# Re-aligning the overlay region, the offset weight-slot buffers and two single-use high-part weight buffers in SBUF

A Trainium2 kernel in raw Bass, reviewed for correctness before it was run.

## The reference

~~~python
import jax, jax.numpy as jnp
from jax import lax
import numpy as np
D_MODEL = 1024
BATCH = 1
SEQ = 512
DEPTH = 2
CHUNK = 64
N_EVEN = (DEPTH + 1) // 2
N_ODD = DEPTH // 2
LRU_WIDTH = 512
LRU_BLOCKS = 8
LRU_BLOCK = LRU_WIDTH // LRU_BLOCKS
LRU_CONV = 4
LRU_C = 8.0
SB_HEADS = 8
SB_HEAD_DIM = 64
SB_WIDTH = SB_HEADS * SB_HEAD_DIM
SB_QBLOCK = 128
EVEN_IN = 2 * LRU_WIDTH + 3 * SB_WIDTH
EVEN_MIX = LRU_WIDTH + SB_WIDTH
SW_HEADS = 16
SW_KV_HEADS = 4
SW_GROUPS = SW_HEADS // SW_KV_HEADS
SW_HEAD_DIM = 64
SW_WINDOW = 128
SW_WINDOW_CHUNKS = SW_WINDOW // CHUNK
ODD_IN = (SW_HEADS + 2 * SW_KV_HEADS) * SW_HEAD_DIM
ROPE_THETA = 10000.0
D_FF = 2816
FFN_CONV = 3
RMS_EPS = 1e-6
kernel_name = "hybrid_rglru_stickbreak_swa_convffn"
def rms_norm(x, g):
    xf = x.astype(jnp.float32)
    y = xf * lax.rsqrt(jnp.mean(xf * xf, axis=-1, keepdims=True) + RMS_EPS) * g.astype(jnp.float32)
    return y.astype(x.dtype)
def causal_dwconv(x, w, b):
    K = w.shape[0]
    S = x.shape[1]
    xp = jnp.pad(x, ((0, 0), (K - 1, 0), (0, 0)))
    y = xp[:, 0:S] * w[0]
    for k in range(1, K):
        y = y + xp[:, k:k + S] * w[k]
    return y + b
def rope(x, pos):
    half = x.shape[-1] // 2
    inv = ROPE_THETA ** (-jnp.arange(half, dtype=jnp.float32) / half)
    ang = pos.astype(jnp.float32)[..., None] * inv
    cos = jnp.cos(ang)[:, :, None, :]
    sin = jnp.sin(ang)[:, :, None, :]
    xf = x.astype(jnp.float32)
    x1, x2 = xf[..., :half], xf[..., half:]
    return jnp.concatenate([x1 * cos - x2 * sin, x2 * cos + x1 * sin], axis=-1).astype(x.dtype)
def rglru(x, w_a, b_a, w_x, b_x, lam):
    B, S, W = x.shape
    xf = x.astype(jnp.float32)
    xb = xf.reshape(B, S, LRU_BLOCKS, LRU_BLOCK)
    r = jax.nn.sigmoid(jnp.einsum('bsnc,ncd->bsnd', xb, w_a.astype(jnp.float32)) + b_a).reshape(B, S, W)
    i = jax.nn.sigmoid(jnp.einsum('bsnc,ncd->bsnd', xb, w_x.astype(jnp.float32)) + b_x).reshape(B, S, W)
    log_a = -LRU_C * r * jax.nn.softplus(-lam.astype(jnp.float32))
    a = jnp.exp(log_a)
    u = jnp.sqrt(-jnp.expm1(2.0 * log_a)) * (i * xf)
    def combine(left, right):
        a1, b1 = left
        a2, b2 = right
        return a1 * a2, a2 * b1 + b2
    _, h = lax.associative_scan(combine, (a, u), axis=1)
    return h.astype(x.dtype)
def stick_breaking(q, k, v):
    B, S, _ = q.shape
    q = q.reshape(B, S, SB_HEADS, SB_HEAD_DIM).transpose(0, 2, 1, 3)
    k = k.reshape(B, S, SB_HEADS, SB_HEAD_DIM).transpose(0, 2, 1, 3)
    v = v.reshape(B, S, SB_HEADS, SB_HEAD_DIM).transpose(0, 2, 1, 3)
    nqb = S // SB_QBLOCK
    qb = q.reshape(B, SB_HEADS, nqb, SB_QBLOCK, SB_HEAD_DIM).transpose(2, 0, 1, 3, 4)
    starts = jnp.arange(nqb, dtype=jnp.int32) * SB_QBLOCK
    key_pos = jnp.arange(S, dtype=jnp.int32)
    scale = SB_HEAD_DIM ** -0.5
    def one_block(args):
        q_blk, start = args
        z = jnp.einsum('bhqd,bhsd->bhqs', q_blk, k).astype(jnp.float32) * scale
        t = start + jnp.arange(SB_QBLOCK, dtype=jnp.int32)
        mask = key_pos[None, :] < t[:, None]
        sp = jnp.where(mask, jax.nn.softplus(z), 0.0)
        log_w = jax.nn.log_sigmoid(z) - (lax.cumsum(sp, axis=3, reverse=True) - sp)
        w = jnp.where(mask, jnp.exp(log_w), 0.0)
        return jnp.einsum('bhqs,bhsd->bhqd', w.astype(v.dtype), v)
    o = lax.map(one_block, (qb, starts))
    return o.transpose(1, 0, 3, 2, 4).reshape(B, S, SB_WIDTH)
def even_mixer(h, w_in, conv_w, conv_b, w_a, b_a, w_x, b_x, lam, w_out):
    u = h @ w_in
    o1 = LRU_WIDTH
    o2 = o1 + LRU_WIDTH
    o3 = o2 + SB_WIDTH
    o4 = o3 + SB_WIDTH
    xr, gr, q, k, v = u[..., :o1], u[..., o1:o2], u[..., o2:o3], u[..., o3:o4], u[..., o4:]
    xr = causal_dwconv(xr, conv_w, conv_b)
    y_a = rglru(xr, w_a, b_a, w_x, b_x, lam) * jax.nn.gelu(gr, approximate=True)
    y_b = stick_breaking(q, k, v)
    return jnp.concatenate([y_a, y_b], axis=-1) @ w_out
def odd_mixer(h, positions, w_qkv, sinks, w_o):
    B, S, _ = h.shape
    nc = S // CHUNK
    u = h @ w_qkv
    nq = SW_HEADS * SW_HEAD_DIM
    nk = SW_KV_HEADS * SW_HEAD_DIM
    q = rope(u[..., :nq].reshape(B, S, SW_HEADS, SW_HEAD_DIM), positions)
    k = rope(u[..., nq:nq + nk].reshape(B, S, SW_KV_HEADS, SW_HEAD_DIM), positions)
    v = u[..., nq + nk:].reshape(B, S, SW_KV_HEADS, SW_HEAD_DIM)
    q = q.reshape(B, nc, CHUNK, SW_KV_HEADS, SW_GROUPS, SW_HEAD_DIM)
    k = k.reshape(B, nc, CHUNK, SW_KV_HEADS, SW_HEAD_DIM)
    v = v.reshape(B, nc, CHUNK, SW_KV_HEADS, SW_HEAD_DIM)
    pad = SW_WINDOW_CHUNKS - 1
    kp = jnp.pad(k, ((0, 0), (pad, 0), (0, 0), (0, 0), (0, 0)))
    vp = jnp.pad(v, ((0, 0), (pad, 0), (0, 0), (0, 0), (0, 0)))
    k_band = jnp.concatenate([kp[:, i:i + nc] for i in range(SW_WINDOW_CHUNKS)], axis=2)
    v_band = jnp.concatenate([vp[:, i:i + nc] for i in range(SW_WINDOW_CHUNKS)], axis=2)
    scores = jnp.einsum('bcqkgd,bcskd->bckgqs', q, k_band).astype(jnp.float32) * (SW_HEAD_DIM ** -0.5)
    band_chunk = jnp.arange(nc)[:, None] - pad + jnp.arange(SW_WINDOW_CHUNKS)[None, :]
    valid = jnp.repeat(band_chunk >= 0, CHUNK, axis=1)
    scores = jnp.where(valid[None, :, None, None, None, :], scores, jnp.finfo(jnp.float32).min)
    sink = sinks.astype(jnp.float32).reshape(SW_KV_HEADS, SW_GROUPS)[None, None, :, :, None, None]
    sink = jnp.broadcast_to(sink, scores.shape[:-1] + (1,))
    p = jax.nn.softmax(jnp.concatenate([scores, sink], axis=-1), axis=-1)[..., :-1]
    o = jnp.einsum('bckgqs,bcskd->bcqkgd', p.astype(v.dtype), v_band)
    return o.reshape(B, S, nq) @ w_o
def conv_ffn(h, w_up, conv_w, conv_b, w_down):
    u = causal_dwconv(h @ w_up, conv_w, conv_b)
    g, val = u[..., :D_FF], u[..., D_FF:]
    return (jax.nn.gelu(g, approximate=True) * val) @ w_down
def setup_inputs(seed: int = 0) -> dict:
    key = jax.random.key(seed)
    ks = jax.random.split(key, 24)
    f32 = jnp.float32
    def nrm(k, shape, fan_in):
        return jax.random.normal(k, shape, f32) * (fan_in ** -0.5)
    def small(k, shape, s=0.01):
        return jax.random.normal(k, shape, f32) * s
    x = jax.random.normal(ks[0], (BATCH, SEQ, D_MODEL), f32)
    positions = jnp.broadcast_to(jnp.arange(SEQ, dtype=jnp.int32)[None, :], (BATCH, SEQ))
    even_w_in = nrm(ks[1], (N_EVEN, D_MODEL, EVEN_IN), D_MODEL)
    even_conv_w = nrm(ks[2], (N_EVEN, LRU_CONV, LRU_WIDTH), LRU_CONV)
    even_conv_b = small(ks[3], (N_EVEN, LRU_WIDTH))
    lru_w_a = nrm(ks[4], (N_EVEN, LRU_BLOCKS, LRU_BLOCK, LRU_BLOCK), LRU_BLOCK)
    lru_b_a = small(ks[5], (N_EVEN, LRU_BLOCKS, LRU_BLOCK))
    lru_w_x = nrm(ks[6], (N_EVEN, LRU_BLOCKS, LRU_BLOCK, LRU_BLOCK), LRU_BLOCK)
    lru_b_x = small(ks[7], (N_EVEN, LRU_BLOCKS, LRU_BLOCK))
    a_c = jax.random.uniform(ks[8], (N_EVEN, LRU_WIDTH), f32, minval=0.9, maxval=0.999)
    a0 = a_c ** (1.0 / LRU_C)
    lru_lambda = jnp.log(a0) - jnp.log1p(-a0)
    even_w_out = nrm(ks[9], (N_EVEN, EVEN_MIX, D_MODEL), EVEN_MIX)
    odd_w_qkv = nrm(ks[10], (N_ODD, D_MODEL, ODD_IN), D_MODEL)
    odd_sinks = small(ks[11], (N_ODD, SW_HEADS), 0.5)
    odd_w_o = nrm(ks[12], (N_ODD, SW_HEADS * SW_HEAD_DIM, D_MODEL), SW_HEADS * SW_HEAD_DIM)
    ffn_w_up = nrm(ks[13], (DEPTH, D_MODEL, 2 * D_FF), D_MODEL)
    ffn_conv_w = nrm(ks[14], (DEPTH, FFN_CONV, 2 * D_FF), FFN_CONV)
    ffn_conv_b = small(ks[15], (DEPTH, 2 * D_FF))
    ffn_w_down = nrm(ks[16], (DEPTH, D_FF, D_MODEL), D_FF)
    norm_mix_pre = 1.0 + small(ks[17], (DEPTH, D_MODEL), 0.05)
    norm_mix_post = 1.0 + small(ks[18], (DEPTH, D_MODEL), 0.05)
    norm_ffn_pre = 1.0 + small(ks[19], (DEPTH, D_MODEL), 0.05)
    norm_ffn_post = 1.0 + small(ks[20], (DEPTH, D_MODEL), 0.05)
    return {"x": x, "positions": positions,
            "even_w_in": even_w_in, "even_conv_w": even_conv_w, "even_conv_b": even_conv_b,
            "lru_w_a": lru_w_a, "lru_b_a": lru_b_a, "lru_w_x": lru_w_x, "lru_b_x": lru_b_x,
            "lru_lambda": lru_lambda, "even_w_out": even_w_out,
            "odd_w_qkv": odd_w_qkv, "odd_sinks": odd_sinks, "odd_w_o": odd_w_o,
            "ffn_w_up": ffn_w_up, "ffn_conv_w": ffn_conv_w, "ffn_conv_b": ffn_conv_b, "ffn_w_down": ffn_w_down,
            "norm_mix_pre": norm_mix_pre, "norm_mix_post": norm_mix_post,
            "norm_ffn_pre": norm_ffn_pre, "norm_ffn_post": norm_ffn_post}
def reference(x, positions, even_w_in, even_conv_w, even_conv_b, lru_w_a, lru_b_a, lru_w_x, lru_b_x,
              lru_lambda, even_w_out, odd_w_qkv, odd_sinks, odd_w_o, ffn_w_up, ffn_conv_w, ffn_conv_b,
              ffn_w_down, norm_mix_pre, norm_mix_post, norm_ffn_pre, norm_ffn_post):
    for layer in range(DEPTH):
        j = layer // 2
        h = rms_norm(x, norm_mix_pre[layer])
        if layer % 2 == 0:
            m = even_mixer(h, even_w_in[j], even_conv_w[j], even_conv_b[j], lru_w_a[j], lru_b_a[j],
                           lru_w_x[j], lru_b_x[j], lru_lambda[j], even_w_out[j])
        else:
            m = odd_mixer(h, positions, odd_w_qkv[j], odd_sinks[j], odd_w_o[j])
        x = x + rms_norm(m, norm_mix_post[layer])
        h = rms_norm(x, norm_ffn_pre[layer])
        f = conv_ffn(h, ffn_w_up[layer], ffn_conv_w[layer], ffn_conv_b[layer], ffn_w_down[layer])
        x = x + rms_norm(f, norm_ffn_post[layer])
    return x
_drawn_inputs = setup_inputs
def setup_inputs(seed=0):
    import zlib
    import numpy as np
    out = dict(_drawn_inputs(seed))
    spreads = {}
    factors = {'lru_b_a': 38.337, 'lru_b_x': 28.481, 'odd_sinks': 8.0, 'ffn_conv_b': 3.924}
    for name, (base, spread) in spreads.items():
        noise = np.random.default_rng([zlib.crc32(name.encode()), seed]).standard_normal(out[name].shape)
        drawn = base * np.exp(spread * noise) if base else spread * noise
        out[name] = __import__('jax').numpy.asarray(drawn.astype(out[name].dtype))
    for name, factor in factors.items():
        out[name] = (out[name] * factor).astype(out[name].dtype)
    return out
~~~

## The kernel before

This version passed the check below.

Parts that the change does not touch are left out, as marked.

~~~python
from contextlib import ExitStack
import numpy as np
import concourse.bass as bass
from concourse import mybir
F32 = mybir.dt.float32
F32R = mybir.dt.float32r
BF16 = mybir.dt.bfloat16
I32 = mybir.dt.int32
ALU = mybir.AluOpType
ACT = mybir.ActivationFunctionType
AX = mybir.AxisListType
P = 128
T = 512
D = 1024
DT = D // P
TT = T // P
LRU = 512
LT = LRU // P
HD = 64
SB_HEADS = 8
PAIRS = SB_HEADS // 2
F = 2816
FT = F // P
CHUNK = 64
NCH = T // CHUNK
KV = 4
EPS = 1e-6
SCALE = HD ** -0.5
RING = 3
UK = 8
DOWN_K = [(0, 8), (8, 16), (16, FT)]
WIDE_K = [(0, 4), (4, 8), (8, 12), (12, 16), (16, 20), (20, FT)]
WIDE_TAIL = 4
N_IN, N_OUT, N_UP, N_DOWN, N_QKV = 10, 4, FT, 4 * len(DOWN_K), 6
U_IN = 0
U_OUT = [N_IN, 0]
U_UP = [U_OUT[0] + N_OUT, 0]
U_DOWN = [U_UP[0] + N_UP, 0]
U_QKV = U_DOWN[0] + N_DOWN
U_OUT[1] = U_QKV + N_QKV
U_UP[1] = U_OUT[1] + N_OUT
U_DOWN[1] = U_UP[1] + N_UP
N_UNITS = U_DOWN[1] + N_DOWN
G_SHIFT = N_DOWN - 4
HALF = T // 2
N_BOUNDARY = 3
V_CONV = 64
V_CONVB, V_BA, V_BX, V_LAM = V_CONV + 16, V_CONV + 20, V_CONV + 24, V_CONV + 28
V_ROWS0 = V_LAM + 4
V_ROWSF = 4 * 2 * FT
def group_of(u):
    shift = 0
    for layer in range(2):
        if u >= U_DOWN[layer] + N_DOWN:
            shift += G_SHIFT
        elif u >= U_DOWN[layer]:
            return U_DOWN[layer] - shift + (u - U_DOWN[layer]) // len(DOWN_K)
    return u - shift
G_QKV = group_of(U_QKV)
G_OUT1 = group_of(U_OUT[1])
U_V = U_QKV + 2
ROPE_UNITS = [U_QKV + j for j in (0, 1, 3, 4, 5)]
U_LAST_OUT = U_OUT[1] + 3
U_OUT_END = U_OUT[0] + N_OUT - 1
OWN_SLOT = U_UP + [U_LAST_OUT, U_OUT_END]
SW_STEPS = 2 * KV
SHIFTED = {2, 7, U_UP[0] + 1, U_QKV, U_QKV + 1, U_QKV + 2, U_UP[1] + 1, *(U_DOWN[0] + 9 + c for c in range(3))}
SHIFT = 320
SLOT_PAD = 512
HALVED = {U_UP[0], U_UP[0] + 1, U_QKV, U_QKV + 1, U_UP[1], U_UP[1] + 1}
def post_squares(bi):
    return 8 * bi
def post_sums(bi):
    return (0, 12, 12 + 8)[bi]
def last_square(bi, h):
    return 6 + h if bi == 1 else 4 + 3 * h
def pre_sums(p):
    return (DT - 1) * p
def a_halves(bi):
    return (0, 3, 4)[bi]
def full_tiles(bi):
    return (0, 1, 4)[bi]
def evacuated(g):
    return g + 1 - N_IN if g < G_QKV else g + 1 - N_IN - N_QKV
def slot(u):
    if u in OWN_SLOT:
        return RING + OWN_SLOT.index(u)
    return (u - sum(u > x for x in OWN_SLOT)) % RING
def buffer(u):
    return RING + len(OWN_SLOT) + slot(u) if u in SHIFTED else slot(u)
def slot_before(u):
    return max((v for v in range(u) if slot(v) == slot(u)), default=-1)
def loaded_at(u):
    return 16 * sum(slot(v) == slot(u) for v in range(2, u + 1))
def build(nc, io, out):
    es = ExitStack()
    def sem(name):
        return es.enter_context(nc.semaphore(name))
    base = (nc.sbuf_base + 31) // 32 * 32
    where = [base]
    def at(name, shape, dt, offset):
        return nc.alloc_sbuf_tensor_at(name, shape, dt, offset=offset)
    def size(shape, dt):
        n = 2 if dt == BF16 else 4
        for s in shape[1:]:
            n *= s
        return (n + 31) // 32 * 32
    def begin_at(r):
        where[0] += (r - where[0]) % 512
    def place(name, shape, dt):
        t = at(name, shape, dt, where[0])
        where[0] += size(shape, dt)
        return t
    w_raw, w_lo, w_hi = [], [], []
    for s in range(RING):
        w_lo.append(at(f"w_lo{s}", [P, UK, 2, P], F32R, where[0]))
        w_raw.append(place(f"w_raw{s}", [P, UK, 2, P], F32))
        w_hi.append(place(f"w_hi{s}", [P, UK, 2, P], F32R))
        where[0] += SLOT_PAD
    x_at = where[0]
    x = place("x", [P, DT, T], F32)
    m_at = where[0]
    m = at("m", [P, DT, T], F32, m_at)
    hx_hi = place("hx_hi", [P, DT, T], F32R)
    hx_lo_f32 = at("hx_lo_f32", [P, DT, T], F32, where[0])
    hx_lo = place("hx_lo", [P, DT, T], F32R)
    const = place("const", [P, 2 * P + 2], F32)
    ident, ones = (const[:, P * i:P * i + P] for i in range(2))
    inv_freq, rope_sign = const[:, 2 * P:2 * P + 1], const[:, 2 * P + 1:2 * P + 2]
    nearest = place("nearest", [P, T], F32)
    vec = place("vec", [P, V_ROWS0 + 2 * V_ROWSF], F32)
    nlam = place("nlam", [P, LT], F32)
    plam = place("plam", [P, LT], F32)
    narrow = place("narrow", [P, 10, 8], F32)
    std = place("std", [P, TT], F32)
    rcol = place("rcol", [P, TT], F32)
    sink = place("sink", [P, 8], F32)
    nsink = place("nsink", [P, 8], F32)
    sink_row = place("sink_row", [P, 16], F32)
    rbc = place("rbc", [P, T], F32)
    tables_at = where[0]
    cos_t = place("cos_t", [P, T], F32)
    sin_t = place("sin_t", [P, T], F32)
    sumsq_at = where[0]
    sumsq = place("sumsq", [P, T], F32)
    tmp0 = where[0]
    ug = place("ug", [P, T], F32)
    uv = place("uv", [P, T], F32)
    cg = place("cg", [P, T], F32)
    cv = place("cv", [P, T], F32)
    begin_at(128)
    g0 = where[0]
    big0 = g0 + 320
    g_hi = place("g_hi", [P, FT, T], F32R)
    g_lo = place("g_lo", [P, FT, T], F32R)
    where[0] += big0 - g0
    assert where[0] <= nc.sbuf_usable_end, (where[0], nc.sbuf_usable_end)
    sq = [at(f"sq{b}", [P, T], F32, tmp0 + (0, 2, 3)[b] * T * 4) for b in range(3)]
    class big:
        at_ = big0
    def inbig(name, shape, dt):
        t = at(name, shape, dt, big.at_)
        big.at_ += size(shape, dt)
        assert big.at_ <= where[0], name
        return t
    SPAN = sum(T - P * j for j in range(TT))
    ROWS_AT = {3: 0, 2: T, 0: 2 * T - P, 1: 2 * T}
    KEYS_AT = {j: ROWS_AT[TT - 1 - j] for j in range(TT)}
    yb_hi = inbig("yb_hi", [P, LT, T], F32R)
    yb_lo = inbig("yb_lo", [P, LT, T], F32R)
    v0 = inbig("v0", [P, TT, LRU], F32)
    q_at = big.at_
    qT = inbig("qT", [P, LT, T], F32)
    K_AT = [big.at_, sumsq_at, tmp0 + 2 * T * 4, tmp0 + 3 * T * 4]
    kT = [inbig("kT0", [P, T], F32), sumsq] + [at(f"kT{2 + i}", [P, T], F32, tmp0 + (2 + i) * T * 4) for i in range(2)]
    sig = [inbig(f"sig{e}", [P, 2 * SPAN], F32) for e in range(2)]
    keep, taken = ([t[:, SPAN * i:SPAN * i + SPAN] for t in sig] for i in range(2))
    w_keys = keep
    warm = at("warm", [P, HALF], F32, big0)
    lru0 = big.at_
    xc = inbig("xc", [P, LT, T], F32)
    ya_hi = at("ya_hi", [P, LT, T], F32R, big.at_)
    lru_a = at("lru_a", [P, LT, T], F32, big.at_)
    lru_r = inbig("lru_r", [P, LT, T], F32)
    ya_lo = at("ya_lo", [P, LT, T], F32R, big.at_)
    lru_i = inbig("lru_i", [P, LT, T], F32)
    gr = at("gr", [P, LT, T], F32, big.at_)
    xc_sw = at("xc_sw", [P, LT, T], F32, big.at_)
    lru_th = inbig("lru_th", [P, LT, T], F32)
    pos_i = at("pos_i", [P, T], I32, big.at_)
    assert big.at_ + T * 4 <= nc.sbuf_usable_end
    gate_w = at("gate_w", [P, 2, LT, P], F32, tables_at)
    ang, turns, angc = (at(n, [P, T], F32, big0 + (24 + i) * T * 4) for i, n in enumerate(("ang", "turns", "angc")))
    for layer in range(2):
        own_at = big0 + (1 + layer) * DT * T * 4
        w_lo.append(at(f"w_lo_x{layer}", [P, UK, 2, P], F32R, own_at))
        w_raw.append(at(f"w_raw_x{layer}", [P, UK, 2, P], F32, own_at))
        w_hi.append(at(f"w_hi_x{layer}", [P, UK, 2, P], F32R, own_at + DT * T * 4))
    shifted = []
    for s in range(RING):
        a = base + s * (2 * UK * 2 * P * 4 + SLOT_PAD) + SHIFT
        shifted.append((at(f"w_lo_s{s}", [P, UK, 2, P], F32R, a), at(f"w_raw_s{s}", [P, UK, 2, P], F32, a),
                        at(f"w_hi_s{s}", [P, UK, 2, P], F32R, a + UK * 2 * P * 4)))
    for slots, t in ((w_lo, hx_lo), (w_raw, hx_lo_f32)):
        for u in (U_LAST_OUT, U_OUT_END):
            assert OWN_SLOT.index(u) == len(slots) - RING
            slots.append(t[:, :, HALF:T].rearrange("p k (b n) -> p k b n", b=2))
    big.at_ = big0
    y_hi = inbig("y_hi", [P, DT, T], F32R)
    y_lo = inbig("y_lo", [P, DT, T], F32R)
    mix0 = big.at_
    big.at_ = mix0
    qr = inbig("qr", [P, KV, NCH, 2, CHUNK], F32)
    kk = at("kk", [P, KV, T], F32, tmp0)
    assert tmp0 + KV * T * 4 <= big0
    v1 = inbig("v1", [P, TT, KV * HD], F32)
    v1s = inbig("v1s", [P, TT, KV * HD], F32)
    rp, rsw = [], []
    for i in range(2):
        if i:
            w_hi.append(at("w_hi_o", [P, UK, 2, P], F32R, big.at_))
        rp.append([inbig(f"rp{i}{b}", [P, T], F32) for b in range(2)])
        rsw.append([inbig(f"rsw{i}{b}", [P, T], F32) for b in range(2)])
    w_hi.append(at("w_hi_e", [P, UK, 2, P], F32R, q_at))
    for lo, raw, hi in shifted:
        w_lo.append(lo)
        w_raw.append(raw)
        w_hi.append(hi)
    prob = [inbig(f"prob{b}", [P, 8, P], F32) for b in range(2)]
    probT = [inbig(f"probT{b}", [P, 8, P], F32) for b in range(2)]
    m_tok = at("m_tok", [P, TT, D], F32, m_at)
    x_tok = at("x_tok", [P, TT, D], F32, x_at)
    x_turn = at("x_turn", [P, TT * D], F32, m_at + TT * D * 4)
    last_gain = at("last_gain", [P, D], F32, tables_at)
    ps = es.enter_context(nc.psum_tensor("ps", [P, 8 * T], F32))
    def bank(b, n=1):
        return ps[:, T * b:T * (b + n)]
    OUT0_BANKS = [6, 0, 4, 2]
    def wide(w):
        return w[:].rearrange("p (k a) b n -> p k (a b n)", a=2)
    def wide_bank(half, t):
        g = group_of(U_DOWN[1])
        if half == 0:
            return bank((group_banks(g), group_banks(g) + 1, 6, 7)[t])
        return bank((group_banks(g + 2), group_banks(g + 2) + 1, turn_bank(0), turn_bank(1))[t])
    def turn_bank(i):
        return group_banks(group_of(U_DOWN[1]) + 1) + i % 2
    def tokens_of(h):
        return slice(HALF * h, HALF * h + HALF)
    def halves(t):
        return t.rearrange("p (h c) -> p h c", h=2)
    def out_tile(u, b0, b):
        if u in HALVED:
            return bank(b0, 2).rearrange("p (h b c) -> p b h c", h=2, b=2)[:, b]
        return halves(bank(b0 + b))
    def group_banks(g):
        if g == G_QKV + N_QKV - 1:
            return 0
        if g >= G_OUT1:
            return (2, 0, 4)[(g - N_IN) % 3]
        if N_IN <= g < N_IN + N_OUT:
            return OUT0_BANKS[g - N_IN]
        return 2 * (g % 3) if g < N_IN else 2 * ((g - N_IN) % 3)
    def out_half_bank(u, h):
        return bank((6, 3)[h] if u == U_LAST_OUT else group_banks(group_of(u)) + h)
    S_BANKS, T_BANK, O_BANK = 4, 6, 7
    def half_bank(n):
        return n if n < 4 else 6 + n % 2
    def norm_bank(p):
        return bank(6 if p else 4)
    def norm_columns(p):
        return bank(7 if p else 5)[:, 0:TT]
    def gate_bank(g):
        return bank((0, 1, 4, 5)[g % 4])
    SB_OUT = 3
    def sb_set(h):
        return 3 * (h % 2)
    warm_ready = sem("warm_ready")
    const_in, nearest_in, vec_in, pos_in, gates_in, sink_in = (sem(n) for n in (
        "const_in", "nearest_in", "vec_in", "pos_in", "gates_in", "sink_in"))
    x_loaded = [sem(f"x_loaded{i}") for i in range(DT)]
    first_in = [sem(f"first_in{n}") for n in range(10)]
    first_hi, first_lo, pregain_in = sem("first_hi"), sem("first_lo"), sem("pregain_in")
    w_loaded = [sem(f"w_loaded{s}") for s in range(RING + len(OWN_SLOT))]
    up_first = sem("up_first")
    w_hi_done, w_lo_done, unit_done, group_evac = (sem(n) for n in (
        "w_hi_done", "w_lo_done", "unit_done", "group_evac"))
    half_mm, half_evac = sem("half_mm"), sem("half_evac")
    hx_hi_done, hx_ready, post_t, x_new, m_first = (sem(n) for n in (
        "hx_hi_done", "hx_ready", "post_t", "x_new", "m_first"))
    sq_done, sum_done, ms_mm, col_mm, log_done, rbc_done, col_log, rcol_done = (sem(n) for n in (
        "sq_done", "sum_done", "ms_mm", "col_mm", "log_done", "rbc_done", "col_log", "rcol_done"))
    psq_done, psum_done, pms_mm, plog_done, prms_done = (sem(n) for n in (
        "psq_done", "psum_done", "pms_mm", "plog_done", "prms_done"))
    ahalf_mm, ahalf_evac = sem("ahalf_mm"), sem("ahalf_evac")
    psq_last = sem("psq_last")
    setup_v, setup_a = sem("setup_v"), sem("setup_a")
    xc_swapped = sem("xc_swapped")
    xc_center, xc_tap, gate_mm, gate_act, lru_act, lru_dve = (sem(n) for n in (
        "xc_center", "xc_tap", "gate_mm", "gate_act", "lru_act", "lru_dve"))
    y_hi_done, y_ready = sem("y_hi_done"), sem("y_ready")
    ya_hi_done, ya_ready, yb_hi_done, yb_ready = (sem(n) for n in ("ya_hi_done", "ya_ready", "yb_hi_done", "yb_ready"))
    z_mm, sig_done, left_done, w_done, w_turned, w_copied, av_mm, lru_sq = (sem(n) for n in (
        "z_mm", "sig_done", "left_done", "w_done", "w_turned", "w_copied", "av_mm", "lru_sq"))
    scaled, center, tapped, gelu_done, prod_done, g_hi_done, g_ready = (sem(n) for n in (
        "scaled", "center", "tapped", "gelu_done", "prod_done", "g_hi_done", "g_ready"))
    rope_sw = [[sem(f"rope_swapped{i}{b}") for b in range(2)] for i in range(2)]
    rope_raw, rope_tables, rope_cos, rope_mul, rope_done, v_shift, v_raw = (sem(n) for n in (
        "rope_raw", "rope_tables", "rope_cos", "rope_mul", "rope_done", "v_shift", "v_raw"))
    k_copied, sinkm_done = sem("k_copied"), sem("sinkm_done")
    s_mm, smax_done, negm_done, p_done, ex_done, sw_step, pn_done, pt_mm, pt_copied, o_mm = (sem(n) for n in (
        "s_mm", "smax_done", "negm_done", "p_done", "ex_done", "sw_step", "pn_done", "pt_mm", "pt_copied", "o_mm"))
    last_gain_in, x_turned, x_tok_in, mtok_mm, mtok_sq, mtok_done = (sem(n) for n in (
        "last_gain_in", "x_turned", "x_tok_in", "mtok_mm", "mtok_sq", "mtok_done"))
    tok_sum, tok_std, tok_rms, out_done, stored = (sem(n) for n in ("tok_sum", "tok_std", "tok_rms", "out_done", "stored"))
    PHASES = [U_IN, U_OUT[0], U_UP[0], U_DOWN[0], U_QKV, U_OUT[1], U_UP[1], U_DOWN[1]]
    FFN_TAPS = V_ROWS0
    def ffn_vec(layer, what, j):
        return FFN_TAPS + V_ROWSF * layer + 2 * FT * what + j
    def gain(which, layer, i):
        c = 16 * which + 8 * layer + i
        return vec[:, c:c + 1]
    def col(c):
        return vec[:, bass.ds(c, 1)] if not isinstance(c, int) else vec[:, c:c + 1]
    def tile_(t, i):
        return t[:, bass.ds(i, 1), :].rearrange("p a t -> p (a t)") if not isinstance(i, int) else t[:, i, :]
    def sw_kw(s, c):
        return HD if s % 2 == 0 and c == 0 else P
    def by_head(t):
        return t.rearrange("p (h c) -> p h c", h=2)
    def y_tokens(t, s):
        kv, hf = s // 2, s % 2
        return t[:, 2 * kv:2 * kv + 2, HALF * hf:HALF * hf + HALF].rearrange("p g (c t) -> p g c t", t=CHUNK)
    def values_out():
        return bank(O_BANK).rearrange("p (c g t) -> p g c t", c=4, g=2)
    def split_at(layer, u):
        return {0: u + 4, 1: None, 2: None}.get(u - U_UP[layer], u + 2)
    block = es.enter_context(nc.Block())
    FIRST_K = [(0, 1), (1, 2), (2, 4), (4, 6), (6, 8)]
    LAST_PIECE = 2 * len(FIRST_K) - 2
    def first_piece(n):
        return n % 2, slice(*FIRST_K[n // 2])
    def piece_signal(n, early, done):
        return done if n >= LAST_PIECE else early
    def piece_wait(engine, n, early, done):
        if n >= LAST_PIECE:
            engine.wait_ge(done, n - LAST_PIECE + 1)
        else:
            engine.wait_ge(early, n + 1)
    def load_piece(engine, n):
        u, ks = first_piece(n)
        engine.dma_start(w_raw[u][:, ks].rearrange("p k b n -> p k (b n)"), io["even_w_in"][4 + 2 * u][:, ks]).then_inc(first_in[n], 16)
    @block.sync
    def _(sp_):
        def slot_free(u, i=None, per=0):
            if i is not None:
                sp_.wait_ge(unit_done, i * per + (u - RING + 1))
            elif slot_before(u) >= 0:
                sp_.wait_ge(unit_done, slot_before(u) + 1)
        def load(u, src, dst=None):
            sp_.dma_start(w_raw[buffer(u)][:] if dst is None else dst, src).then_inc(w_loaded[slot(u)], 16)
        def cols(w, c0):
            return w[c0 // (2 * P)]
        def whole(s, k=UK):
            return w_raw[s][:, 0:k].rearrange("p k b n -> p k (b n)")
        def load_cols(u, w, c0):
            slot_free(u)
            load(u, cols(w, c0), whole(buffer(u)))
        w_in, w_qkv = io["even_w_in"], io["odd_w_qkv"]
        order = [1024, 1536, 2048, 0, 256, 1280, 1792, 2304, 512, 768]
        def load_x(i):
            sp_.dma_start(x[:, i, :], io["x_t"][P * i:P * i + P, :]).then_inc(x_loaded[i], 16)
        load_x(0)
        load_piece(sp_, 0)
        load_piece(sp_, 1)
        load_x(1)
        load_piece(sp_, 2)
        load_piece(sp_, 3)
        for q in (2, 4, 6):
            load_x(q)
            load_piece(sp_, 2 + q)
            load_piece(sp_, 3 + q)
            load_x(q + 1)
        sp_.dma_start(const[:], io["consts"][:, 0:2 * P + 2]).then_inc(const_in, 16)
        sp_.dma_start(nearest[:], io["consts"][:, 2 * P + 2:]).then_inc(nearest_in, 16)
        sp_.dma_start(vec[:, 16:], io["vectors"][:, 16:]).then_inc(vec_in, 16)
        load_cols(2, w_in, order[2])
        sp_.dma_start(pos_i[:], io["positions"][0:1, :].broadcast_to([P, T])).then_inc(pos_in, 16)
        sp_.dma_start(sink_row[:], io["odd_sinks"][0:1, :].broadcast_to([P, 16])).then_inc(sink_in, 16)
        for g, name in enumerate(("lru_w_a", "lru_w_x")):
            wv = io[name][0].rearrange("(i a) c d -> a c i d", a=2)
            for a in range(2):
                r = HD * (a if g == 0 else 1 - a)
                sp_.dma_start(gate_w[r:r + HD, g, :, HD * a:HD * a + HD], wv[a]).then_inc(gates_in, 16)
        for u in range(3, N_IN):
            load_cols(u, w_in, order[u])
            if u == 7:
                sp_.wait_ge(xc_tap, 3 * LT)
                for a in range(2):
                    r = HD * (1 - a)
                    sp_.dma_start(xc_sw[r:r + HD], xc[HD * a:HD * a + HD]).then_inc(xc_swapped, 16)
        for layer in range(2):
            if layer == 1:
                def swap_halves(i):
                    for b in range(2):
                        sp_.wait_ge(rope_raw, 2 * i + b + 1)
                        for a in range(4):
                            c = a ^ 1
                            sp_.dma_start(rsw[i % 2][b][32 * a:32 * a + 32, :], rp[i % 2][b][32 * c:32 * c + 32, :]).then_inc(rope_sw[i % 2][b], 16)
                for j, c0 in enumerate((D, 0, D + KV * HD, 256)):
                    load_cols(U_QKV + j, w_qkv, c0)
                swap_halves(0)
                swap_halves(1)
                load_cols(U_QKV + 4, w_qkv, 512)
                load_cols(U_QKV + 5, w_qkv, 768)
                sp_.wait_ge(rope_done, 4)
                for kv in range(KV):
                    a, b = kv % 2, 1 - kv % 2
                    sp_.dma_start(kk[HD * b:HD * b + HD, kv, :], kk[HD * a:HD * a + HD, kv, :]).then_inc(k_copied, 16)
                sp_.wait_ge(v_raw, 4)
                sp_.dma_start(v1s[0:64, 1:TT, :], v1[64:128, 0:TT - 1, :]).then_inc(v_shift, 16)
                sp_.dma_start(v1s[64:128, 1:TT, :], v1[0:64, 1:TT, :]).then_inc(v_shift, 16)
                for i in (2, 3, 4):
                    swap_halves(i)
# ... lines 425 to 539 left out
    def _(act):
        def split_hi(u, k=UK, i=None, per=RING, cnt=0):
            s = slot(u)
            at_ = loaded_at(u)
            act.wait_ge(w_loaded[s], at_ if i is None else i * cnt + at_)
            act.activation(w_hi[buffer(u)][:, 0:k], w_raw[buffer(u)][:, 0:k], ACT.Copy).then_inc(w_hi_done, 1)
        def square(p, i, src):
            if i >= 2:
# ... lines 548 to 582 left out
        def first_split_hi(n):
            u, ks = first_piece(n)
            act.wait_ge(first_in[n], 16)
            act.activation(w_hi[u][:, ks], w_raw[u][:, ks], ACT.Copy).then_inc(piece_signal(n, first_hi, w_hi_done), 1)
        def first_hx_hi(i):
            act.wait_ge(x_loaded[i], 16)
# ... lines 589 to 882 left out
    def _(dve):
        def split_lo(u, k=UK, i=None):
            s = buffer(u)
            dve.wait_ge(w_hi_done, u + 1 if i is None else i * RING + (u + 1))
            dve.tensor_tensor(w_lo[s][:, 0:k], w_raw[s][:, 0:k], w_hi[s][:, 0:k], ALU.subtract).then_inc(w_lo_done, 1)
        def split_lo_part(u, k0, k1):
            s = buffer(u)
            dve.wait_ge(w_hi_done, u + 1)
            ins = dve.tensor_tensor(w_lo[s][:, k0:k1], w_raw[s][:, k0:k1], w_hi[s][:, k0:k1], ALU.subtract)
            if k1 == UK:
                ins.then_inc(w_lo_done, 1)
        def split_columns(u):
            s = buffer(u)
            dve.wait_ge(w_hi_done, u + 1)
            for b, done in enumerate((up_first, w_lo_done)):
                dve.tensor_tensor(w_lo[s][:, :, b], w_raw[s][:, :, b], w_hi[s][:, :, b], ALU.subtract).then_inc(done, 1)
        dve.memset(narrow[:, 9, 0:1], EPS)
        dve.memset(warm[:], 1.0).then_inc(warm_ready, 1)
        def first_split_lo(n):
            u, ks = first_piece(n)
            piece_wait(dve, n, first_hi, w_hi_done)
            dve.tensor_tensor(w_lo[u][:, ks], w_raw[u][:, ks], w_hi[u][:, ks], ALU.subtract).then_inc(piece_signal(n, first_lo, w_lo_done), 1)
        def first_hx_lo(i):
            dve.wait_ge(hx_hi_done, i + 1)
# ... lines 907 to 916 left out
        dve.wait_ge(first_in[0], 16)
        dve.tensor_copy(w_hi[0][:, 0:1], w_raw[0][:, 0:1]).then_inc(first_hi, 1)
        dve.wait_ge(pregain_in, 16)
        first_hx_lo(0)
# ... lines 921 to 1334 left out
    def _(pe):
# ... lines 1336 to 1352 left out
        def weights(u, k, b):
            s = buffer(u)
            return w_hi[s][:, k, b, :], w_lo[s][:, k, b, :]
        def columns(u, ks, src, b0, k_first=0, k_last=UK - 1, koff=0, signal_first=False, hooks=None):
            for b in range(2):
# ... lines 1358 to 1365 left out
        def tokens(u, b0, hooks):
            s = buffer(u)
            for t in range(TT):
                dst = ps[:, T * b0 + 256 * t:T * b0 + 256 * t + 256]
                tt = slice(P * t, P * t + P)
                for k in range(UK):
                    if (t, k) in hooks:
                        hooks[t, k]()
                    r = [w[s][:, k].rearrange("p b n -> p (b n)") for w in (w_hi, w_lo)]
                    last = three(dst, hx_hi[:, k, tt], hx_lo[:, k, tt], r[0], r[1], k == 0, k == UK - 1)
            return last
# ... lines 1377 to 1437 left out
        def half(n, between=None):
# ... lines 1439 to 1443 left out
            if u in (2, 7):
                for t in (2 * b, 2 * b + 1):
                    tt = slice(P * t, P * t + P)
                    for k in range(UK):
                        if between:
                            between(UK * (t % 2) + k)
                        r = [w[buffer(u)][:, k].rearrange("p b n -> p (b n)") for w in (w_hi, w_lo)]
                        last = three(dst[:, 256 * (t % 2):256 * (t % 2) + 256], hx_hi[:, k, tt], hx_lo[:, k, tt], r[0], r[1], k == 0, k == UK - 1)
            else:
# ... lines 1453 to 1663 left out
        def wide_part(half, t, c):
            u = U_DOWN[1] + len(WIDE_K) * half + c
            k0, k1 = WIDE_K[c]
            r_hi, r_lo = wide(w_hi[buffer(u)]), wide(w_lo[buffer(u)])
            for k in range(k0, k1):
                last = three(wide_bank(half, t), g_hi[:, k, P * t:P * t + P], g_lo[:, k, P * t:P * t + P],
# ... lines 1670 to 1814 left out
_INS = ["positions", "lru_w_a", "lru_w_x", "odd_sinks", "norm_ffn_post"]
_VECTORS = ["norm_mix_pre", "norm_mix_post", "norm_ffn_pre", "norm_ffn_post", "even_conv_w", "even_conv_b",
# ... lines 1817 to 1841 left out
def kernel(**inputs):
# ... lines 1843 to 1847 left out
    for name in _INS + list(laid_out):
        a = np.ascontiguousarray(laid_out[name] if name in laid_out else inputs[name])
        arrays[f"in_{name}"] = a
        io[name] = nc.dram_tensor(f"in_{name}", a.shape, mybir.dt.from_np(a.dtype), kind="ExternalInput").ap()
    out = nc.dram_tensor("out", (1, T, D), F32, kind="ExternalOutput").ap()
# ... lines 1853 to 1856 left out
~~~

## The change

The change reduces the address offset between ordinary and shifted weight buffers from 320 to 128 bytes. It ties the start of the overlay region to the same constant, so `big0` sits `SHIFT` bytes above `g0`. The two high-part buffers for the last output-projection units are also moved by `SHIFT`, one down and one up. The moved weight buffers and the activations they multiply then start at different residues modulo 512, while the instruction streams and semaphores stay the same.

~~~diff
--- before.py
+++ after.py
@@ -64,9 +64,9 @@
 U_OUT_END = U_OUT[0] + N_OUT - 1
 OWN_SLOT = U_UP + [U_LAST_OUT, U_OUT_END]
 SW_STEPS = 2 * KV
 SHIFTED = {2, 7, U_UP[0] + 1, U_QKV, U_QKV + 1, U_QKV + 2, U_UP[1] + 1, *(U_DOWN[0] + 9 + c for c in range(3))}
-SHIFT = 320
+SHIFT = 128
 SLOT_PAD = 512
 HALVED = {U_UP[0], U_UP[0] + 1, U_QKV, U_QKV + 1, U_UP[1], U_UP[1] + 1}
 def post_squares(bi):
     return 8 * bi
@@ -149,9 +149,9 @@
     cg = place("cg", [P, T], F32)
     cv = place("cv", [P, T], F32)
     begin_at(128)
     g0 = where[0]
-    big0 = g0 + 320
+    big0 = g0 + SHIFT
     g_hi = place("g_hi", [P, FT, T], F32R)
     g_lo = place("g_lo", [P, FT, T], F32R)
     where[0] += big0 - g0
     assert where[0] <= nc.sbuf_usable_end, (where[0], nc.sbuf_usable_end)
@@ -217,12 +217,12 @@
     v1s = inbig("v1s", [P, TT, KV * HD], F32)
     rp, rsw = [], []
     for i in range(2):
         if i:
-            w_hi.append(at("w_hi_o", [P, UK, 2, P], F32R, big.at_))
+            w_hi.append(at("w_hi_o", [P, UK, 2, P], F32R, big.at_ - SHIFT))
         rp.append([inbig(f"rp{i}{b}", [P, T], F32) for b in range(2)])
         rsw.append([inbig(f"rsw{i}{b}", [P, T], F32) for b in range(2)])
-    w_hi.append(at("w_hi_e", [P, UK, 2, P], F32R, q_at))
+    w_hi.append(at("w_hi_e", [P, UK, 2, P], F32R, q_at + SHIFT))
     for lo, raw, hi in shifted:
         w_lo.append(lo)
         w_raw.append(raw)
         w_hi.append(hi)
~~~

## The check

The check is the build for the chip, then a run in the instruction-level simulator with its race detector on. The run must end, and the outputs must be finite and agree with the reference within bounds. The ways it can end:

A. it passes
B. a data race: two accesses to the same memory (SBUF, PSUM or DRAM) that nothing orders, a PSUM bank conflict among them
C. a semaphore race: a wait that different increments can meet, or an increment or clear that is not ordered with a wait and can change what the wait sees
D. deadlock or hang: instructions wait on each other for ever, whether the build finds the cycle, the simulator stops, or the run times out
E. NaN or inf turns up in an output or on the way
F. wrong values: finite, but they differ from the reference by more than the check allows
G. a read of memory that was never written or still holds another tile's data, or an access out of bounds
H. the build refuses the kernel: no space, an operand or instruction that the hardware rules do not allow, or a check of the builder such as low-precision accumulation
I. the chip stops the program with an error

## The review, before the run

The diff changes only addresses. Semaphore counts, PSUM banks, shapes, dtypes and arithmetic are untouched. The question is which pairs of buffers now share bytes, and whether an existing wait orders each pair.

**Space and alignment: safe.**
- `where[0]` ends at `big0 + 90112`, 192 bytes lower than before.
- The longest overlay chain ends at 32768 + 16384 + 8192 + 16384 + 16384 = 90112, so the `inbig` asserts hold.
- All offsets remain multiples of 32, which suits fp32 operands.

**Shifted ring buffers: safe.** A shifted slot spans bytes 128 to 16512 of a 16896-byte slot, so it stays inside `SLOT_PAD`. Reuse of a slot goes through `slot_before(u)` and `unit_done`, as before.

**`g_hi`/`g_lo` against the overlay: safe.**
- Overlay buffers on 2048-byte boundaries straddle tile j and tile j+1 for any offset between 0 and 2048. Moving from 320 to 128 leaves the same pairs.
- `w_hi_e` covers g0+24832 to g0+33024, tiles 12 to 16, the same set as before.
- `w_hi_o` starts at g0+65536 and touches one tile fewer than before.

**`w_hi_o` (unit `U_LAST_OUT`, 57): doubtful.**
- It was exactly `rp[1]` plus `rsw[1]`, big0+65536 to big0+73728. It now begins 128 bytes lower, inside the tail of `rsw[0][1]`.
- `rsw[0]` serves rope groups 0, 2 and 4, and group 4 is the last one. The write by `split_hi(57)` must now follow the last read for group 4; before, only group 3 mattered.
- The raw weights for unit 57 live in `hx_lo`, so they cannot load before the QKV matmuls end. That does not by itself order the swap DMA and multiply of group 4.
- The attention handshakes may cover it, but no visible line does.

**`w_hi_e` (unit `U_OUT_END`, 13): least trusted.**
- Its old range was big0+24576 to big0+32768, exactly `qT`. The new range is big0+24704 to big0+32896.
- The upper 128 bytes overlap `kT[0]`. This is harmless if the write already waited for every score matmul, because the keys die with the queries.
- The same bytes also belong to `w_hi_x0`. With `own_at = big0 + (1 + layer) * DT * T * 4`, layer 0 has raw weights at big0+16384 to big0+24576 and `w_hi_x0` at big0+32768 to big0+40960.
- `w_hi_e` used to fit the 8192-byte hole between those two buffers exactly. Now its k=7, b=1, columns 96 to 127 share bytes with k=0, b=0, columns 0 to 31 of `w_hi_x0`.

Units 13 and 14 are neighbours in time. Unit 14 has its own slot, so `slot_before(14)` is -1 and its load waits for no earlier unit in a ring. `split_hi` waits only for `act.wait_ge(w_loaded[s], ...)`.

`split_at` names neither 15, 16 nor 17, so those units are split before the up-projection loop. Unit 15 reuses the slot of unit 10, and 16 that of 11. Because `w_hi_done` counts in unit order, 14 is split before 15.

ScalarE is therefore very likely to write `w_hi_x0` while TensorE still works on units 11 to 13. TensorE reads k=7, b=1 of unit 13 at the end of that unit. VectorE's `split_lo(13)` reads the same bytes as well.

The engines are independent and ordered only by semaphores, as the Trainium skill's "Trainium Architecture — The Big Picture" states. Safety would need a hidden wait before `split_hi(14)`, such as a ScalarE wait for `unit_done >= 14`. The old layout gave no reason for one, and it would defeat the early load.

If the order happened to be enforced the wrong way round, 32 weight columns of unit 13 would be corrupted for k=7. With no order at all, the race detector reports it first.

The layer 1 analogue is clear: `w_hi_x1` ends at big0+57344, well below `w_hi_o`.

**Numerics, NaN, hang: unchanged.** No count or expression moved, and overlapping bytes always hold finite written data.

Chances: A 0.27, B 0.63, C 0.01, D 0.01, E 0.01, F 0.05, G 0.01, H 0.01, I 0.00.

Forecast: B

## The result

The version failed with a data race.

~~~text
RaceCondition: Single-core race (core 0)
READ(w_hi_e_141) without proper synchronization with prior op WRITE(w_hi_x0_113) which is Activation instruction #106, but this READ is only synchronized with Activation instructions through #97.
Prior Instruction I-849 : ACT Activation wait:S[w_loaded3]>=16 out=[dt.float32r@w_hi_x0_113_set:[[2048, 128], [1, 2048]]] in=[dt.float32@w_raw_x0_112_set:[[2048, 128], [1, 2048]], 0, 1, 0] func=ActivationFunctionType.Copy  update:S[w_hi_done]++1
Current Instruction I-4739 :  PE Matmult out=[dt.float32@ps_set+1280:[[4096, 128], [1, 256]]] in=[dt.float32r@yb_hi_87_set+1536:[[2048, 128], [1, 256]], dt.float32r@w_hi_e_141_set+1920:[[2048, 128], [1, 128]]] start_tensor_calc=False stop_tensor_calc=False tile_size=(128, 128) tile_position=(0, 0) 
~~~

## The repair

A later version passed the same check. Against the failing version:

~~~diff
--- before.py
+++ after.py
@@ -184,19 +184,19 @@
     lru_r = inbig("lru_r", [P, LT, T], F32)
     ya_lo = at("ya_lo", [P, LT, T], F32R, big.at_)
     lru_i = inbig("lru_i", [P, LT, T], F32)
     gr = at("gr", [P, LT, T], F32, big.at_)
     xc_sw = at("xc_sw", [P, LT, T], F32, big.at_)
     lru_th = inbig("lru_th", [P, LT, T], F32)
     pos_i = at("pos_i", [P, T], I32, big.at_)
     assert big.at_ + T * 4 <= nc.sbuf_usable_end
     gate_w = at("gate_w", [P, 2, LT, P], F32, tables_at)
-    ang, turns, angc = (at(n, [P, T], F32, big0 + (24 + i) * T * 4) for i, n in enumerate(("ang", "turns", "angc")))
+    ang, turns, angc = (at(n, [P, T], F32, big0 + (12 + i) * T * 4) for i, n in enumerate(("ang", "turns", "angc")))
     for layer in range(2):
         own_at = big0 + (1 + layer) * DT * T * 4
         w_lo.append(at(f"w_lo_x{layer}", [P, UK, 2, P], F32R, own_at))
         w_raw.append(at(f"w_raw_x{layer}", [P, UK, 2, P], F32, own_at))
         w_hi.append(at(f"w_hi_x{layer}", [P, UK, 2, P], F32R, own_at + DT * T * 4))
     shifted = []
     for s in range(RING):
         a = base + s * (2 * UK * 2 * P * 4 + SLOT_PAD) + SHIFT
         shifted.append((at(f"w_lo_s{s}", [P, UK, 2, P], F32R, a), at(f"w_raw_s{s}", [P, UK, 2, P], F32, a),
@@ -215,19 +215,19 @@
     assert tmp0 + KV * T * 4 <= big0
     v1 = inbig("v1", [P, TT, KV * HD], F32)
     v1s = inbig("v1s", [P, TT, KV * HD], F32)
     rp, rsw = [], []
     for i in range(2):
         if i:
             w_hi.append(at("w_hi_o", [P, UK, 2, P], F32R, big.at_ - SHIFT))
         rp.append([inbig(f"rp{i}{b}", [P, T], F32) for b in range(2)])
         rsw.append([inbig(f"rsw{i}{b}", [P, T], F32) for b in range(2)])
-    w_hi.append(at("w_hi_e", [P, UK, 2, P], F32R, q_at + SHIFT))
+    w_hi.append(at("w_hi_e", [P, UK, 2, P], F32R, big0 + 20 * T * 4 + SHIFT))
     for lo, raw, hi in shifted:
         w_lo.append(lo)
         w_raw.append(raw)
         w_hi.append(hi)
     prob = [inbig(f"prob{b}", [P, 8, P], F32) for b in range(2)]
     probT = [inbig(f"probT{b}", [P, 8, P], F32) for b in range(2)]
     m_tok = at("m_tok", [P, TT, D], F32, m_at)
     x_tok = at("x_tok", [P, TT, D], F32, x_at)
     x_turn = at("x_turn", [P, TT * D], F32, m_at + TT * D * 4)
~~~

## Which parts matter

Each of these was run through the same check:

- only the part of the repair at lines 193 to 193 (from `ang, turns, angc = (at(n, [P, T], F32, big0 + (24 + i) * T * 4) for i,`) of the failing version: failed with a data race ("RaceCondition: Single-core race (core 0) / WRITE(ang_108) without proper synchronization with prior op READ(w_hi_e_141) which is DVE instruction #149, but this WRITE is only synchronized with DVE instructions through #144. / Prior Instruction I-2172 : DVE TensorTensor wait:S[w_hi_done]>=14 out=[dt.float32r@hx_lo_62_set+256:[[4096, 128], [512, 8], [1, 256]]] in=[dt.float32@hx_lo_f32_61_set+256:[[4096, 128], [512, 8], [1, 256]], dt.float32r@w_hi_e_141_set:[[2048, 128], [1, 2048]]] op=AluOpType.subtract  update:S[w_lo_done]++1")
- only the part of the repair at lines 224 to 224 (from `w_hi.append(at("w_hi_e", [P, UK, 2, P], F32R, q_at + SHIFT))`) of the failing version: failed with a data race ("RaceCondition: Single-core race (core 0) / WRITE(ang_108) without proper synchronization with prior op READ(w_hi_e_141) which is DVE instruction #149, but this WRITE is only synchronized with DVE instructions through #144. / Prior Instruction I-2172 : DVE TensorTensor wait:S[w_hi_done]>=14 out=[dt.float32r@hx_lo_62_set+256:[[4096, 128], [512, 8], [1, 256]]] in=[dt.float32@hx_lo_f32_61_set+256:[[4096, 128], [512, 8], [1, 256]], dt.float32r@w_hi_e_141_set:[[2048, 128], [1, 2048]]] op=AluOpType.subtract  update:S[w_lo_done]++1")

## Why

**The fault.** The cause is one address: `w_hi.append(at("w_hi_e", [P, UK, 2, P], F32R, q_at + SHIFT))`. Offsets below are bytes per partition from `big0`.

- `yb_hi`, `yb_lo` and `v0` take 8192 bytes each, so `q_at` is 24576.
- For layer 0, `own_at` is 16384. `w_raw_x0` therefore covers 16384 to 24576, and `w_hi_x0`, placed at `own_at + DT * T * 4`, covers 32768 to 40960.
- The hole between them is exactly 8192 bytes, the size of one high-part buffer.
- At `q_at`, `w_hi_e` filled that hole exactly. At `q_at + 128` it covers 24704 to 32896 and runs 128 bytes into `w_hi_x0`.

Those 128 bytes are elements 2016 to 2047 of `w_hi_e`: k=7, b=1, columns 96 to 127. They are also elements 0 to 31 of `w_hi_x0`.

**The message.** `w_hi_e` is buffer 6, used by unit 13 (`U_OUT_END`). `w_hi_x0` is buffer 3, used by unit 14 (`U_UP[0]`), which matches the reported `w_loaded3`.

The reported write is `split_hi(14)`, and its only printed wait is `S[w_loaded3]>=16`. That wait covers unit 14's load and names no TensorE semaphore.

The reported read starts at `w_hi_e_141_set+1920`. That is 7·256 + 128, so k=7, b=1, and its 128 columns include the shared 32.

TensorE's waits cover ScalarE only through #97, while the write is #106. Nothing in the other direction holds that write until unit 13's matmuls are done. The old layout needed no such order because the buffers did not touch.

**The repair.** Line 224 moves `w_hi_e` to `big0 + 20 * T * 4 + SHIFT`, which is 41088 to 49280. That lies above the end of `w_hi_x0` at 40960, so the reported pair is disjoint.

The new end passes 49152, where `ang` began (`24 * T * 4`), and overlaps it by 128 bytes. Line 193 moves `ang`, `turns` and `angc` to 24576 to 30720, inside the hole `w_hi_e` left.

**The runs of parts.** Both lines are needed. The two partial runs print the same message, from different overlaps.

- Line 224 alone: `w_hi_e` reaches into `ang` by 49152 to 49280. The `ang` write is not ordered after the `split_lo(13)` read.
- Line 193 alone: `ang` covers 24576 to 26624 while `w_hi_e` still starts at 24704. `turns` and `angc` also lie wholly inside it. The overlap with `w_hi_x0` remains as well, but another race is reported first.

The repair cures the fault: it separates the bytes and leaves every wait alone. The other edits of the change stay in the passing version and are not at fault: `SHIFT = 128`, `big0 = g0 + SHIFT`, and `w_hi_o` at `big.at_ - SHIFT`.

Putting `w_hi_e` back at `q_at` would also remove the overlap with `w_hi_x0`, at the cost of its 128-byte offset; not run.

**Not settled.** Which ScalarE instruction #97 is lies in lines left out. The new place of `w_hi_e` lies over `sig`, its last 128 bytes share addresses with `w_hi_x1` (49152 to 57344), and `ang`, `turns` and `angc` now lie over `qT`; that these pairs are ordered is shown only by the passing run. How wrong the failing version's output would have been is not shown, because the race stopped the check.

## On a chip

Harm is likely on a chip, though no chip run is shown: if `split_hi(14)` lands first, the matmuls of unit 13 at k=7, b=1 read unit 14's high parts in 32 weight columns, without any error being raised by the code. The size of the damage is not shown. This rests on the code's addresses and on the Trainium skill's "Trainium Architecture — The Big Picture", which says engines run in parallel and that unsynchronised access to the same memory is a real hazard.

## The review in hindsight

The review was right in letter, buffers and bytes. The deciding step was comparing the moved buffer with its address neighbours as well as with the buffer it had replaced: "`w_hi_e` used to fit the 8192-byte hole between those two buffers exactly." From there it named k=7, b=1, columns 96 to 127, and the tool reported a read at element 1920, the block that holds them.

The core of the ordering argument also held. It saw that `slot_before(14)` is -1 and that `split_hi` waits only for the load, and the printed wait is `S[w_loaded3]>=16`. It left room for a hidden wait in the omitted lines, which was fair.

Its second suspicion, `w_hi_o` against `rsw[0][1]`, did not come true: the repaired version keeps that address and passes. The review had already ranked it below `w_hi_e`.

## What to carry to other kernels

When a buffer at a hand-chosen address is moved even slightly, list the byte ranges on both sides of its new position, including buffers placed from another base expression (`q_at` here against `own_at`). A buffer that exactly filled a hole has no slack, and two buffers that never touched may have no wait between them. Check the new home in the same way: moving `w_hi_e` alone exchanged one racing 128-byte overlap for another, with `ang`.
